# A change to a kernel

A Trainium2 kernel in Tile. Each change is traced through the code before it is run; then its result is given, and at the end why.

## The inputs

From the reference program:

~~~python
D_MODEL = 2048
BATCH = 1
SEQ = 256
DEPTH = 1
GRID_W = 64
NA_HEADS = 16
NA_HEAD_DIM = 64
NA_WIDTH = NA_HEADS * NA_HEAD_DIM
WIN_ROWS = 8
WIN_COLS = 16
F_GROUPS = 4
F_GROUP_DIM = 256
F_WIDTH = F_GROUPS * F_GROUP_DIM
MIX_IN_WIDTH = 3 * NA_WIDTH + F_WIDTH
N_BRANCHES = 2
N_GROUPS = 4
EXPERTS_PER_GROUP = 8
N_EXPERTS = N_GROUPS * EXPERTS_PER_GROUP
TOP_K = 2
D_EXPERT = 512
EXPERT_BLOCK = 128
N_MOD = 6
EPS = 1e-6
NEG_INF = -1e30
kernel_name = 'hybrid_na_fnet_hmoe_encoder'
_drawn_inputs = setup_inputs
def setup_inputs(seed: int = 0) -> dict:
    key = jax.random.key(seed)
    ks = jax.random.split(key, 24)
    L, D = DEPTH, D_MODEL
    return {
        'x': _normal(ks[0], (BATCH, SEQ, D), 1.0),
        'c': _normal(ks[1], (BATCH, D), 1.0),
        'norm1_g': 1.0 + _normal(ks[2], (L, D), 0.02),
        'norm2_g': 1.0 + _normal(ks[3], (L, D), 0.02),
        'ada_w': _normal(ks[4], (L, D, N_MOD * D), 0.5 * D ** -0.5),
        'ada_b': _normal(ks[5], (L, N_MOD * D), 0.02),
        'mix_in_w': _normal(ks[6], (L, D, MIX_IN_WIDTH), D ** -0.5),
        'na_rpb': _normal(ks[7], (L, NA_HEADS, 2 * WIN_ROWS - 1, 2 * WIN_COLS - 1), 0.1),
        'na_out_w': _normal(ks[8], (L, NA_WIDTH, D), NA_WIDTH ** -0.5),
        'fourier_out_w': _normal(ks[9], (L, F_WIDTH, D), F_WIDTH ** -0.5),
        'branch_gate_w': _normal(ks[10], (L, D, N_BRANCHES * D), D ** -0.5),
        'branch_gate_b': _normal(ks[11], (L, N_BRANCHES * D), 0.02),
        'mix_out_w': _normal(ks[12], (L, D, D), D ** -0.5),
        'router_group_w': _normal(ks[13], (L, D, N_GROUPS), D ** -0.5),
        'router_group_b': _normal(ks[14], (L, N_GROUPS), 0.01),
        'router_expert_w': _normal(ks[15], (L, D, N_EXPERTS), D ** -0.5),
        'router_expert_b': _normal(ks[16], (L, N_EXPERTS), 0.01),
        'expert_w_gate': _normal(ks[17], (L, N_EXPERTS, D, D_EXPERT), D ** -0.5),
        'expert_w_up': _normal(ks[18], (L, N_EXPERTS, D, D_EXPERT), D ** -0.5),
        'expert_w_down': _normal(ks[19], (L, N_EXPERTS, D_EXPERT, D), D_EXPERT ** -0.5),
        'final_g': 1.0 + _normal(ks[20], (D,), 0.02),
    }
def setup_inputs(seed=0):
    import zlib
    import numpy as np
    out = dict(_drawn_inputs(seed))
    spreads = {}
    factors = {'norm1_g': 8.0,
     'norm2_g': 6.378,
     'ada_b': 3.294,
     'na_rpb': 8.0,
     'branch_gate_b': 8.0,
     'router_group_b': 8.0,
     'router_expert_b': 8.0,
     'final_g': 2.879}
    for name, (base, spread) in spreads.items():
        noise = np.random.default_rng([zlib.crc32(name.encode()), seed]).standard_normal(out[name].shape)
        drawn = base * np.exp(spread * noise) if base else spread * noise
        out[name] = jnp.asarray(drawn.astype(out[name].dtype))
    for name, factor in factors.items():
        out[name] = (out[name] * factor).astype(out[name].dtype)
    return out
~~~

## The kernel

This version passes the check below. Parts that the changes do not touch are left out, as marked.

~~~python
from contextlib import ExitStack
import numpy as np
import concourse.bass as bass
import concourse.tile as tile
from concourse import mybir
F32 = mybir.dt.float32
F32R = mybir.dt.float32r
I32 = mybir.dt.int32
AF = mybir.ActivationFunctionType
OP = mybir.AluOpType
AX = mybir.AxisListType
P = 128
D = 2048
T = 256
KC = D // P
EPS = 1e-6
NEG = -1e30
NE = 32
CAP = 32
NQ = NE // 4
WIN = (0, 32, 96, 128)
C_ID, C_LT, C_ONE, C_SEL, C_SELR, C_IOTA, C_DESC, C_THR, C_END = (
    0, 128, 256, 384, 416, 452, 484, 516, 524)
V_SH1, V_SC1, V_SH2, V_SC2, V_N1, V_N2, V_GB = 0, 16, 32, 48, 64, 80, 96
# ... lines 25 to 37 left out
def dft_tables():
    n = np.arange(256)
    tok = (n % 4) * 64 + n // 4
    a = 2 * np.pi * ((n[:, None] * n[None, :]) % 256) / 256
    f = np.concatenate([np.cos(a)[:, :129], np.sin(a)[:, 1:128]], 1) / 16
    b = 2 * np.pi * ((tok[:, None] * tok[None, :]) % 256) / 256
    t = np.stack([f, np.cos(b) / 16, np.sin(b) / 16])
    t = t.reshape(3, 2, P, 256).transpose(2, 0, 1, 3)
    return np.ascontiguousarray(t.reshape(P, 3 * 512)).astype(np.float32)
def build(tc, A, out, dbg=None):
    nc = tc.nc
    PS = bass.MemoryType.PSUM
    dbg = dbg or {}
    def pool(name, side="left", bufs=1, space=None, **kw):
        es = ExitStack()
        if space is None:
            p = es.enter_context(tc.tile_pool(name=name, bufs=bufs, side=side, **kw))
        else:
            p = es.enter_context(tc.tile_pool(name=name, bufs=bufs, space=space, **kw))
        return p, es
    cp, _cp = pool("cp")
    wp, _wp = pool("wp", bufs=2 * NW)
    r0, _r0 = pool("r0", "right")
    acc, _acc = pool("acc", bufs=4, space=PS)
    att, _att = pool("att", space=PS)
    mp, _mp = pool("mp", bufs=2, space=PS)
    uid = [0]
    def nm(s):
        uid[0] += 1
        return f"{s}_{uid[0]}"
    def mps():
        return mp.tile([P, 512], F32, tag="m", name=nm("m"))
    def s4(shape, s, dt=F32):
        return r0.tile(shape, dt, tag="s4", bufs=6, name=nm(s))
    def a8(s, shape=(P, D)):
        return r0.tile(list(shape), F32, tag="a8", bufs=2, name=nm(s))
    def load(src):
        w = wp.tile([P, 1024], F32, tag="w", name=nm("w"))
        nc.sync.dma_start(w, src)
        return w
    def split(src, hi, lo):
        nc.scalar.copy(hi, src)
        nc.vector.tensor_tensor(lo, src, hi.bitcast(F32), op=OP.subtract)
    def split_w(w):
        hi, lo = s4([P, 1024], "hi", F32R), s4([P, 1024], "lo", F32R)
        split(w, hi, lo)
        return hi, lo
    def mm(ps, lhsT, rhs, start, stop):
        return nc.tensor.matmul(ps, lhsT, rhs, start=start, stop=stop, skip_group_check=True)
    def t_part(w, accs, hh, hl, kc0, first, last):
        hi, lo = split_w(w)
        for blk in range(4):
            ps = accs[blk // 2][:, blk % 2, :]
            for kj in range(2):
                kc = kc0 + kj
                c = slice(kj * 512 + blk * 128, kj * 512 + blk * 128 + 128)
                mm(ps, hi[:, c], hh(kc), first and kj == 0 and blk % 2 == 0, False)
                mm(ps, hi[:, c], hl(kc), False, False)
                mm(ps, lo[:, c], hh(kc), False, last and kj == 1)
    def n_part(w, accs, hh, hl, kc0, first, last):
        hi, lo = split_w(w)
        for tb in range(2):
            ps = accs[tb].rearrange("p a b -> p (a b)")
            t = slice(tb * P, tb * P + P)
            for kj in range(2):
                a, b = hh(kc0 + kj)[:, t], hl(kc0 + kj)[:, t]
# ... lines 104 to 107 left out
    def acc_tiles():
        return [acc.tile([P, 2, 256], F32, tag="acc", name=nm("acc")) for _ in range(2)]
    def rstd_of(pl, ss, n):
# ... lines 111 to 116 left out
        nc.vector.tensor_scalar(t, t, -0.5, 1.5, op0=OP.mult, op1=OP.add)
        nc.vector.tensor_tensor(r, r, t, op=OP.mult)
# ... lines 119 to 122 left out
    cst = cp.tile([P, C_END], F32, name="cst")
    c16 = cp.tile([16, P], F32, name="c16")
    vec = cp.tile([P, P], F32, name="vec")
    vecT = cp.tile([P, P], F32, name="vecT")
    condT = cp.tile([P, KC], F32, name="condT")
    wr = cp.tile([P, KC, 36], F32, name="wr")
    rb = cp.tile([1, 36], F32, name="rb")
    ident = cst[:, C_ID:C_ID + P]
    ones = cst[:, C_ONE:C_ONE + P]
    nc.scalar.dma_start(c16, A["c"])
    nc.scalar.dma_start(cst, A["cst"])
    nc.scalar.dma_start(vec, A["vec"])
    xt = [a8("xt") for _ in range(2)]
    for tb in range(2):
        nc.scalar.dma_start(xt[tb], A["x"][:, tb, :])
    nc.gpsimd.dma_start(wr, A["wr"])
    nc.gpsimd.dma_start(rb, A["rb"])
    ra, _ra = pool("ra", "right")
    rf, _rf = pool("rf", "right")
    mg, _mg = pool("mg")
    r1, _r1 = pool("r1")
# ... lines 144 to 155 stand in the diff
    def hhf(kc):
# ... lines 157 to 217 stand in the diff
            nc.vector.tensor_tensor(d, d, vecT[:, V_SH2:V_SH2 + 16], op=OP.add)
        else:
            nc.vector.scalar_tensor_tensor(d, d, 1.0, vecT[:, V_SC2:V_SC2 + 16], op0=OP.add, op1=OP.add)
            nc.vector.tensor_tensor(d, d, vecT[:, V_N2:V_N2 + 16], op=OP.mult)
        return d
    def ada_rows(a, dst):
        for cb in range(4):
            pr = mps()
# ... lines 226 to 246 stand in the diff
        for s in range(n):
            f(load(src[s]), acs, a, b, 2 * s, s == 0, s == n - 1)
            ada_some(ada)
        return acs
    qkv = {0: [ra.tile([P, 1024], F32, tag=t, name=nm(t)) for t in "qkv"]}
    us = [rf.tile([P, 1024], F32, name=nm("u")) for _ in range(2)]
    m = [mg.tile([P, 4, T], F32, tag="m", bufs=4, name=nm("m")) for _ in range(4)]
    first = [("t", A["mixw"][6], us[0], 1.0), ("t", A["mixw"][7], us[1], 1.0),
# ... lines 255 to 262 stand in the diff
    for tb in range(2):
        nc.scalar.activation(xTv[:, tb * D:tb * D + D], xt[tb], AF.Square, accum_out=ss1[:, tb:tb + 1])
    rs1 = rstd_of(xp, ss1, 2)
    for tb in range(2):
        nc.vector.tensor_scalar(xt[tb], xt[tb], rs1[:, tb:tb + 1], None, op0=OP.mult)
    for k2 in range(8):
        px = acc.tile([P, 512], F32, tag="acc", name=nm("px"))
        for i in range(2):
            for tb in range(2):
                kc = 2 * k2 + i
# ... lines 273 to 298 stand in the diff
    _xp.close()
    def sig(dst, src, c):
        nc.scalar.activation(dst, src, AF.Sigmoid, bias=vecT[:, V_GB + c:V_GB + c + 1])
    for s in range(4):
        for blk in range(4):
            sig(m[s][:, blk, :], m[s][:, blk, :], 16 + 4 * s + blk)
    gp_, _gp = pool("gp")
    def gate_section(s):
        acs = section("t", A["gatew"][s], hhf, hlf, 8)
        g = gp_.tile([P, 4, T], F32, tag="g", bufs=3, name=nm("g"))
        for blk in range(4):
            sig(g[:, blk, :], acs[blk // 2][:, blk % 2, :], 4 * s + blk)
        return g
    yp, _yp = pool("yp")
    yfh = yp.tile([P, 8, T], F32R, tag="h", name="yfh")
    yfl = yp.tile([P, 8, T], F32R, tag="l", name="yfl")
# ... lines 315 to 321 stand in the diff
    nc.vector.tensor_scalar(fl[:, 3], fl[:, 2].bitcast(F32), -1.0, None, op0=OP.mult)
    zh = rf.tile([P, 2, 258], F32R, name="zh")
    zl = rf.tile([P, 2, 258], F32R, name="zl")
    for z in (zh, zl):
        for c in (129, 257):
            nc.vector.memset(z[:, :, c:c + 1].bitcast(F32), 0.0)
    def three(ps, sh, sl, mh, ml, first, last):
        mm(ps, sh, mh, first, False)
        mm(ps, sh, ml, False, False)
        mm(ps, sl, mh, False, last)
    def fourier_group(g):
        uh = rf.tile([P, 2, T], F32R, tag="uh", bufs=1, name=nm("uh"))
        ul = rf.tile([P, 2, T], F32R, tag="ul", bufs=1, name=nm("ul"))
        split(us[g // 2][:, 512 * (g % 2):512 * (g % 2) + 512].rearrange("p (a b) -> p a b", a=2), uh, ul)
        pz = mps().rearrange("p (a b) -> p a b", a=2)
        for tb in range(2):
            t = slice(tb * P, tb * P + P)
            for kc in range(2):
                three(pz[:, tb, :], uh[:, kc, t], ul[:, kc, t], fh[:, 0, kc, :], fl[:, 0, kc, :], kc == 0, kc == 1)
        for a, b, o in ((0, 129, 0), (129, 256, 130)):
            split(pz[:, :, a:b], zh[:, :, o:o + b - a], zl[:, :, o:o + b - a])
        py = mps().rearrange("p (a b) -> p a b", a=2)
        for ch in range(2):
            c0 = slice(ch, ch + P)
            s0 = slice(129 + ch, 129 + ch + P)
# ... lines 347 to 354 left out
    for s in range(4):
        acs = section("t", A["fow"][s], lambda k: yfh[:, k, :], lambda k: yfl[:, k, :], 4)
# ... lines 357 to 365 left out
    def sel(b, j0, j1, sign, base):
        o = 64 * (b % 2)
        v = msk[o:o + 64, b // 2, 4 * j0:4 * j1].rearrange("p (j r) -> p j r", r=4)
        nc.gpsimd.affine_select(v, v, pattern=[[4 * sign, j1 - j0], [0, 4]], compare_op=OP.is_ge, fill=NEG,
                                base=base + 4 * sign * j0, channel_multiplier=-sign)
# ... lines 371 to 377 left out
    def qkv_section(half):
        q, k, v = qkv[half] = [ra.tile([P, 1024], F32, tag=t, name=nm(t)) for t in "qkv"]
        for i, (dst, kind) in enumerate(((q, "t"), (k, "t"), (v, "n"))):
            acs = section(kind, A["mixw"][3 * half + i], hhf, hlf, 8)
            for b in range(2):
                nc.scalar.activation(dst[:, 512 * b:512 * b + 512], acs[b].rearrange("p a b -> p (a b)"), AF.Copy,
                                     scale=0.125 if i == 0 else 1.0)
    def attention(half):
# ... lines 386 to 394 left out
        for i in range(4):
            bt = rb_.tile([P, 2, 2, P], F32, tag="bias", bufs=2, name=nm("bias"))
# ... lines 397 to 407 left out
            st = rb_.tile([P, 12], F32, tag="st", bufs=2, name=nm("st"))
            nc.vector.tensor_reduce(st[:, 0:4], sb, axis=AX.X, op=OP.max, negate=True)
            for u in range(4):
                nc.scalar.activation(sb[:, u, :], sb[:, u, :], AF.Exp, bias=st[:, u:u + 1],
                                     accum_out=st[:, 4 + u:5 + u])
# ... lines 413 to 419 left out
            po = mps()
# ... lines 421 to 435 left out
    for s in range(4):
        g = gna[s]
        acs = section("t", A["now"][s], lambda k: ath[:, k, :], lambda k: atl[:, k, :], 4)
# ... lines 439 to 441 left out
        for dst, t in ((mh, "mh"), (ml, "ml")):
            dst[s] = mt.tile([P, 4, T], F32R, name=nm(t))
# ... lines 444 to 454 left out
    x1p, _x1p = pool("x1p")
    x1 = x1p.tile([P, 2, D], F32, name="x1")
    nc.sync.dma_start(x1, A["x"])
    rt, _rt = pool("rt")
    wx2, _wx2 = pool("wx2", bufs=NW2)
# ... lines 460 to 463 left out
    pc = mps()
    for kc in range(KC):
        mm(pc[0:1, 0:36], B2[:, kc:kc + 1], wr[:, kc, :], kc == 0, kc == KC - 1)
    crow = rt.tile([1, 36], F32, name="crow")
    nc.vector.tensor_tensor(crow, pc[0:1, 0:36], rb, op=OP.add)
    pc = mps()
    mm(pc[:, 0:36], ones[0:1, :], crow, True, True)
    cbr = rt.tile([P, 36], F32, name="cbr")
    nc.vector.tensor_copy(cbr, pc[:, 0:36])
    plg = att.tile([P, 512], F32, tag="s", name="plg")
    ss2 = rt.tile([P, 2, 4], F32, name="ss2")
    g1r = res["g1"]
    warm = rt.tile([P, 1], F32, name="warm")
    def residual(cb, acs):
        c = slice(512 * cb, 512 * cb + 512)
        for tb in range(2):
            tmp = s4([P, 512], "t")
            nc.vector.tensor_tensor(tmp, acs[tb].rearrange("p a b -> p (a b)"), g1r[:, c], op=OP.mult)
            nc.vector.tensor_tensor(x1[:, tb, c], x1[:, tb, c], tmp, op=OP.add)
            nc.scalar.activation(tmp, x1[:, tb, c], AF.Square, accum_out=ss2[:, tb, cb:cb + 1])
    def router_part(cb):
        for pr in range(2):
            px = mps()
            for i in range(2):
                kc = 4 * cb + 2 * pr + i
                for tb in range(2):
                    nc.tensor.transpose(px[:, T * i + P * tb:T * i + P * tb + P],
                                        x1[:, tb, kc * P:kc * P + P], ident)
            xt2 = s4([P, 2, T], "x1t")
            nc.scalar.copy(xt2, px.rearrange("p (a b) -> p a b", a=2))
            for i in range(2):
                kc = 4 * cb + 2 * pr + i
                mm(plg[64 * i:64 * i + 36, 0:T], wra[:, kc, :], xt2[:, i, :], kc < 2, kc >= KC - 2)
    for cb in range(4):
# ... lines 498 to 512 stand in the diff
    for i in range(2):
        nc.vector.tensor_copy(lgs[64 * i:64 * i + 36, :], plg[64 * i:64 * i + 36, 0:T])
    sst = rt.tile([P, 2], F32, name="sst")
    nc.vector.tensor_reduce(sst, ss2, axis=AX.X, op=OP.add)
    rs2 = rstd_of(rt, sst, 2)
    pl = mps()
    for tb in range(2):
        mm(pl[:, 36 * tb:36 * tb + 36], lgs[:, tb * P:tb * P + P], cst[:, C_SELR:C_SELR + 36], True, True)
    lg = rt.tile([P, 2, 36], F32, name="lg")
    for tb in range(2):
        nc.vector.scalar_tensor_tensor(lg[:, tb, :], pl[:, 36 * tb:36 * tb + 36], rs2[:, tb:tb + 1], cbr,
                                       op0=OP.mult, op1=OP.add)
    show("lg", lg)
    el = lg[:, :, 0:32].rearrange("p t (g e) -> p t g e", g=4)
    gl = lg[:, :, 32:36]
    desc = cst[:, C_DESC:C_DESC + 32]
    def sm(shape, s):
        return rt.tile([P] + shape, F32, name=nm(s))
    def onehot(v, n, k):
        mx, eq, d, mi = sm([n], "mx"), sm([n, k], "eq"), sm([n, k], "dd"), sm([n], "mi")
        nc.vector.tensor_reduce(mx, v, axis=AX.X, op=OP.max)
        nc.vector.tensor_tensor(eq, v, mx[:, :, None].to_broadcast([P, n, k]), op=OP.is_equal)
        nc.vector.tensor_tensor(d, eq, desc[:, None, 0:k].to_broadcast([P, n, k]), op=OP.mult)
        nc.vector.tensor_reduce(mi, d, axis=AX.X, op=OP.max)
        nc.vector.tensor_tensor(eq, d, mi[:, :, None].to_broadcast([P, n, k]), op=OP.is_equal)
# ... lines 538 to 540 left out
    nc.vector.tensor_tensor(ge, gl, gm[:, :, None].to_broadcast([P, 2, 4]), op=OP.subtract)
    off, e1, e2 = sm([2, 4], "off"), sm([2, 32], "e1"), sm([2, 32], "e2")
    nc.vector.tensor_scalar(off, gh, -NEG, NEG, op0=OP.mult, op1=OP.add)
    nc.vector.tensor_tensor(e1.rearrange("p t (g e) -> p t g e", g=4), el,
                            off[:, :, :, None].to_broadcast([P, 2, 4, 8]), op=OP.add)
    h1, m1 = onehot(e1, 2, 32)
    nc.vector.scalar_tensor_tensor(e2, h1, 3 * NEG, e1, op0=OP.mult, op1=OP.add)
    h2, m2 = onehot(e2, 2, 32)
    ma, wt, wt2 = sm([2, 32], "ma"), sm([2, 32], "wt"), sm([2, 32], "wt2")
    nc.vector.tensor_tensor(ma, h1, h2, op=OP.add)
    prk = mps()
    mm(prk[:, 0:32], cst[:, C_LT:C_LT + P], ma[:, 0, :], True, True)
    mm(prk[:, 32:64], ones, ma[:, 0, :], True, False)
    mm(prk[:, 32:64], cst[:, C_LT:C_LT + P], ma[:, 1, :], False, True)
    rk, rkl = sm([2, 32], "rk"), sm([2, 32], "rkl")
    nc.vector.scalar_tensor_tensor(rk, prk[:, 0:64].rearrange("p (t e) -> p t e", t=2), 1.0, ma,
                                   op0=OP.add, op1=OP.mult)
    nc.vector.tensor_scalar(rk, rk, -1.0, None, op0=OP.add)
    nc.gpsimd.tensor_copy(rkl, rk)
    pcn = mps()
    mm(pcn[0:1, 0:32], ones[:, 0:1], ma[:, 0, :], True, False)
    mm(pcn[0:1, 0:32], ones[:, 0:1], ma[:, 1, :], False, True)
    cn = rt.tile([1, 48], F32, name="cn")
    nc.vector.tensor_copy(cn[:, 16:48], pcn[0:1, 0:32])
# ... lines 565 to 582 stand in the diff
            w = p.tile([P, 2048], F32, tag="w", name=nm("w"))
# ... lines 584 to 592 stand in the diff
        gr, gw = gt[:, 0], gt[:, 1]
        for tb in range(2):
            o = gw[:, tb].rearrange("p (e s) -> p e s", e=4)
            nc.vector.tensor_tensor(o, rank[:, tb, es, None].to_broadcast([P, 4, CAP]),
                                    cst[:, None, C_IOTA:C_IOTA + CAP].to_broadcast([P, 4, CAP]), op=OP.is_equal)
            nc.vector.tensor_scalar(gr[:, tb], gw[:, tb], rs2[:, tb:tb + 1], None, op0=OP.mult)
        hq = a8("hq", (P, KC, P))
        for k4 in range(4):
            ph = pe.tile([P, 4, P], F32, tag="ph", bufs=2, name=nm("ph"))
            for i in range(4):
                kc = 4 * k4 + i
                for tb in range(2):
                    mm(ph[:, i, :], x1[:, tb, kc * P:kc * P + P], gr[:, tb], tb == 0, tb == 1)
                if i % 2:
                    nc.vector.tensor_scalar(hq[:, kc, :], ph[:, i, :], A2[:, kc:kc + 1], B2[:, kc:kc + 1],
                                            op0=OP.mult, op1=OP.add)
                else:
                    nc.scalar.activation(hq[:, kc, :], ph[:, i, :], AF.Identity, bias=B2[:, kc:kc + 1],
                                         scale=A2[:, kc:kc + 1])
        return hq, gw
    def quad(q, hq, gw, base, get, tail=None):
        es = slice(4 * q, 4 * q + 4)
        for tb in range(2):
            o = gw[:, tb].rearrange("p (e s) -> p e s", e=4)
            nc.vector.tensor_tensor(o, o, wt[:, tb, es, None].to_broadcast([P, 4, CAP]), op=OP.mult)
        pt = pe.tile([P, 512], F32, tag="pt", bufs=1, name=nm("pt"))
        for tb in range(2):
            nc.tensor.transpose(pt[:, tb * P:tb * P + P], gw[:, tb], ident)
        gwt = s4([P, T], "gwt")
        nc.vector.tensor_copy(gwt, pt[:, 0:T])
        pg = pe.tile([P, 512], F32, tag="pg", bufs=1, name=nm("pg"))
        pu = pe.tile([P, 512], F32, tag="pu", bufs=1, name=nm("pu"))
        for s in range(KC):
            for u, ps in ((0, pg), (1, pu)):
# ... lines 627 to 634 stand in the diff
            nc.tensor.transpose(pt[:, kc * P:kc * P + P], at_[:, 1, kc * P:kc * P + P], ident)
# ... lines 636 to 642 stand in the diff
                for j in range(4):
# ... lines 644 to 657 stand in the diff
    w1, w2, ex = sm([2], "w1"), sm([2], "w2"), sm([2], "ex")
    nc.vector.tensor_tensor(ex, m2, m1, op=OP.subtract)
    nc.scalar.activation(ex, ex, AF.Exp)
    nc.vector.tensor_scalar(w1, ex, 1.0, None, op0=OP.add)
    nc.vector.reciprocal(w1, w1)
    nc.vector.tensor_tensor(w1, w1, gp, op=OP.mult)
    nc.vector.tensor_tensor(w2, w1, ex, op=OP.mult)
    nc.vector.tensor_tensor(wt, h1, w1[:, :, None].to_broadcast([P, 2, 32]), op=OP.mult)
    nc.vector.tensor_tensor(wt2, h2, w2[:, :, None].to_broadcast([P, 2, 32]), op=OP.mult)
    nc.vector.tensor_tensor(wt, wt, wt2, op=OP.add)
    show("wt", wt)
    g2r = rt.tile([P, D], F32, name="g2r")
    for cb in range(4):
        pr = pe.tile([P, 512], F32, tag="po", bufs=1, name=nm("pr"))
        mm(pr, ones, ada_state[3][:, 512 * cb:512 * cb + 512], True, True)
        nc.scalar.copy(g2r[:, 512 * cb:512 * cb + 512], pr)
    nc.gpsimd.tensor_copy(rkl, rk)
    nri = rt.tile([1, 1], I32, name="nri")
    nc.vector.tensor_reduce(cn[:, 0:1], cn[:, 16:48], axis=AX.X, op=OP.max)
    nc.vector.tensor_scalar(cn[:, 2:10], cst[0:1, C_THR:C_THR + 8], cn[:, 0:1], None, op0=OP.is_lt)
    nc.vector.tensor_reduce(cn[:, 1:2], cn[:, 2:10], axis=AX.X, op=OP.add)
# ... lines 679 to 717 stand in the diff
    c = np.ascontiguousarray
    x = g["x"][0].reshape(4, 64, D).transpose(1, 0, 2).reshape(2, P, D)
# ... lines 720 to 728 stand in the diff
                                 g["norm2_g"][0].reshape(16, P), g["branch_gate_b"][0].reshape(32, P)]))
    a["ada_b_row"] = c(ab.reshape(6, D)[[2, 5]])
    def sections(w):
        k, n = w.shape
        return c(w.reshape(k // 256, 2, P, n // 512, 512).transpose(3, 0, 2, 1, 4).reshape(n // 512, k // 256, P, 1024))
    s = sections(g["mix_in_w"][0])
    a["mixw"] = c(s[[0, 2, 4, 1, 3, 5, 6, 7]])
    a["gatew"] = sections(g["branch_gate_w"][0])
    a["now"] = sections(g["na_out_w"][0])
    f = g["fourier_out_w"][0].reshape(4, 2, P, D)
    a["fow"] = sections(np.stack([f[:, 0], f[:, 1, ::-1]], 1).reshape(1024, D))
    a["mow"] = sections(g["mix_out_w"][0])
    a["wr"] = c(np.concatenate([g["router_expert_w"][0], g["router_group_w"][0]], 1)
                .reshape(16, P, 36).transpose(1, 0, 2))
    a["rb"] = c(np.concatenate([g["router_expert_b"][0], g["router_group_b"][0]])[None])
    rpb = np.concatenate([g["na_rpb"][0], np.zeros((16, 15, 1), np.float32)], 2)
    b, cc, r = (v.reshape(-1) for v in np.meshgrid(np.arange(4), np.arange(16), np.arange(4), indexing="ij"))
    j, kr = (v.reshape(-1) for v in np.meshgrid(np.arange(32), np.arange(4), indexing="ij"))
    off = np.array([15, 7, 7, -1])[b]
    dc = j[None, :] - cc[:, None] + off[:, None]
    dc = np.where((dc >= 0) & (dc <= 30), dc, 31)
    dr = kr[None, :] - r[:, None] + 7
    t = rpb[:, dr, dc].reshape(8, 2, 2, P, P)
    a["rpb"] = c(t.transpose(0, 3, 1, 2, 4))
    eg = g["expert_w_gate"][0].reshape(8, 4, 16, P, 512)
    eu = g["expert_w_up"][0].reshape(8, 4, 16, P, 512)
    ed = g["expert_w_down"][0].reshape(8, 4, 4, P, 4, 512)
    exw = np.empty((8, 48, P, 4, 512), np.float32)
    exw[:, 0:32:2] = eg.transpose(0, 2, 3, 1, 4)
    exw[:, 1:32:2] = eu.transpose(0, 2, 3, 1, 4)
    exw[:, 32:] = ed.transpose(0, 4, 2, 3, 1, 5).reshape(8, 16, P, 4, 512)
    a["exw"] = exw.reshape(8, 48, P, 2048)
    a["fg"] = c(g["final_g"][None])
    return a
def kernel(**inputs):
    import concourse.bacc as bacc
    from concourse.bass_utils import run_bass_kernel_spmd
    nc = bacc.Bacc("TRN2", target_bir_lowering=False, num_devices=1)
# ... lines 767 to 773 stand in the diff
~~~

## The check

Each version is built for the chip and then run in the instruction-level simulator with its race detector on. The run must end, and the outputs must be finite and agree with the reference within bounds. A version can fail by a data race, a semaphore race, a deadlock, NaN or inf, wrong values, a read of memory that it has not written, or a refusal by the build. The simulator fills memory that was never written with NaN and refuses most reads of bytes that still belong to an earlier tile. Tile gives a tile its slot at its first write; tiles of one tag take their slots in the order in which the code first writes them, while other ready work may be reordered; a deadlock over slots is found when the kernel is built.

## Change 1, to the kernel above

~~~diff
--- before.py
+++ after.py
@@ -144,12 +144,18 @@
     hh = r1.tile([P, KC, T], F32R, name="hh")
     hl = r1.tile([P, KC, T], F32R, name="hl")
     xp, _xp = pool("xp")
-    condB = xp.tile([P, KC, 32], F32, name="condB")
+    condR = xp.tile([P, D], F32, name="condR")
+    for i in range(2):
+        crow = wp.tile([P, 1024], F32, tag="w", name=nm("crow"))
+        nc.sync.dma_start(crow[0:1, :], A["c"].rearrange("a b -> (a b)")[None, 1024 * i:1024 * i + 1024])
+        for j in range(2):
+            ps = acc.tile([P, 512], F32, tag="acc", name=nm("pc"))
+            mm(ps, ones[0:1, :], crow[0:1, 512 * j:512 * j + 512], True, True)
+            nc.scalar.activation(condR[:, 1024 * i + 512 * j:1024 * i + 512 * j + 512], ps, AF.Silu)
     nc.scalar.activation(c16, c16, AF.Silu)
     pt = mps()
     nc.tensor.transpose(pt[:, :16], c16, ident[:16, :16])
     nc.vector.tensor_copy(condT, pt[:, :16])
-    nc.vector.tensor_copy(condB, condT[:, :, None].to_broadcast([P, KC, 32]))
     pt = mps()
     nc.tensor.transpose(pt[:, :P], vec, ident)
     nc.vector.tensor_copy(vecT, pt[:, :P])
@@ -157,61 +163,53 @@
         return hh[:, kc, :]
     def hlf(kc):
         return hl[:, kc, :]
-    def mac(a, w, kc, first=False):
+    def dot(w, dst, kh):
+        nc.vector.scalar_tensor_tensor(w, w, 1.0, condR[:, 1024 * kh:1024 * kh + 1024], op0=OP.mult, op1=OP.mult,
+                                       accum_out=dst)
+    def mac(a, w, kc, first):
         if first:
             nc.vector.tensor_scalar(a, w, condT[:, kc:kc + 1], None, op0=OP.mult)
         else:
             nc.vector.scalar_tensor_tensor(a, w, condT[:, kc:kc + 1], a, op0=OP.mult, op1=OP.add)
-    def col_sums(a, n, lhsT, pl):
+    def modulation(dst, parts, k, vs, vc, vn):
+        bi = [vecT[:, v + k.start:v + k.stop] for v in (vs, vc, vn)]
+        nc.vector.tensor_tensor(dst, parts[:, :, :, 0], parts[:, :, :, 1], op=OP.add)
+        nc.vector.tensor_tensor(dst[:, 0], dst[:, 0], bi[0], op=OP.add)
+        nc.vector.scalar_tensor_tensor(dst[:, 1], dst[:, 1], 1.0, bi[1], op0=OP.add, op1=OP.add)
+        nc.vector.tensor_tensor(dst[:, 1], dst[:, 1], bi[2], op=OP.mult)
+    ada1_q = [(pr, i, u, kh) for pr in range(8) for i in range(2) for u in range(2) for kh in range(2)]
+    ada1_n = len(ada1_q)
+    ada1_parts = {}
+    def ada1_some(n):
+        for _ in range(min(n, len(ada1_q))):
+            pr, i, u, kh = ada1_q.pop(0)
+            if (i, u, kh) == (0, 0, 0):
+                ada1_parts[pr] = xp.tile([P, 2, 2, 2], F32, tag="ap", bufs=2, name=nm("ap"))
+            dot(load(A["ada1"][u, 2 * pr + i, kh]), ada1_parts[pr][:, u, i, kh:kh + 1], kh)
+            if (i, u, kh) == (1, 1, 1):
+                h_pair(pr)
+    def h_pair(pr):
+        k = slice(2 * pr, 2 * pr + 2)
+        ab = xp.tile([P, 2, 2], F32, tag="ab", bufs=2, name=nm("ab"))
+        modulation(ab, ada1_parts.pop(pr), k, V_SH1, V_SC1, V_N1)
+        hf = s4([P, 2, T], "hf")
+        nc.vector.tensor_scalar(hf[:, 0, :], xT[:, 2 * pr, :], ab[:, 1, 0:1], ab[:, 0, 0:1], op0=OP.mult, op1=OP.add)
+        nc.scalar.activation(hf[:, 1, :], xT[:, 2 * pr + 1, :], AF.Identity, bias=ab[:, 0, 1:2], scale=ab[:, 1, 1:2])
+        split(hf, hh[:, k, :], hl[:, k, :])
+    def col_sums(a, n):
         ps = mps()
         for j in range(4):
-            mm(ps[32 * j:32 * j + 32, 0:n], lhsT[:, 0:32], a[:, n * j:n * j + n], True, True)
+            mm(ps[32 * j:32 * j + 32, 0:n], ones[:, 0:32], a[:, n * j:n * j + n], True, True)
         t = s4([P, n], "cs")
         nc.scalar.copy(t, ps[:, 0:n])
         pt = mps()
         for i in range(n // P):
             nc.tensor.transpose(pt[:, P * i:P * i + P], t[:, P * i:P * i + P], ident)
         return pt[:, 0:n].rearrange("p (i j r) -> p j i r", j=4, r=32)[:, :, :, 0]
-    ada1_acc = {}
-    def ada1_step(p, kc):
-        w = load(A["ada1"][p, kc])
-        if p == 0:
-            if kc == 0:
-                ada1_acc[p] = [mps(), mps()]
-            for part in range(2):
-                j = kc % 4
-                mm(ada1_acc[p][part][32 * j:32 * j + 32, :], condB[:, kc, :], w[:, 512 * part:512 * part + 512],
-                   kc < 4, kc >= KC - 4)
-        else:
-            if kc == 0:
-                ada1_acc[p] = xp.tile([P, 1024], F32, tag="a1", bufs=1, name=nm("a1"))
-            mac(ada1_acc[p], w, kc, kc == 0)
-    def h_piece(p):
-        a = ada1_acc.pop(p)
-        if p == 0:
-            t = xp.tile([P, 1024], F32, tag="a1", bufs=1, name=nm("a1"))
-            nc.scalar.copy(t[:, 0:512], a[0])
-            nc.vector.tensor_copy(t[:, 512:1024], a[1])
-            a = t
-        cs = col_sums(a, 256, cst[:, C_SEL:C_SEL + 32] if p == 0 else ones, xp)
-        ab = xp.tile([P, 2, 4], F32, tag="ab", bufs=2, name=nm("ab"))
-        abv = ab.rearrange("p a (b c) -> p (a b) c", c=2)
-        bi = [vecT[:, v + 4 * p:v + 4 * p + 4] for v in (V_SH1, V_SC1, V_N1)]
-        nc.vector.tensor_copy(abv, cs)
-        nc.vector.tensor_tensor(ab[:, 0], ab[:, 0], bi[0], op=OP.add)
-        nc.vector.scalar_tensor_tensor(ab[:, 1], ab[:, 1], 1.0, bi[1], op0=OP.add, op1=OP.add)
-        nc.vector.tensor_tensor(ab[:, 1], ab[:, 1], bi[2], op=OP.mult)
-        hf = s4([P, 4, T], "hf")
-        for i in range(4):
-            nc.vector.tensor_scalar(hf[:, i, :], xT[:, 4 * p + i, :], ab[:, 1, i:i + 1], ab[:, 0, i:i + 1],
-                                    op0=OP.mult, op1=OP.add)
-            if i % 2:
-                k = slice(4 * p + i - 1, 4 * p + i + 1)
-                split(hf[:, i - 1:i + 1, :], hh[:, k, :], hl[:, k, :])
     ada_q = [(part, kc, hf) for part in (2, 1, 0, 3) for kc in range(KC) for hf in range(2)]
     ada_state, res = {}, {}
     def ada_cols(a, part):
-        cs = col_sums(a, 512, ones, cp)
+        cs = col_sums(a, 512)
         d = cp.tile([P, 16], F32, name=nm("ab2"))
         nc.vector.tensor_copy(d.rearrange("p (j i) -> p j i", j=4), cs)
         if part == 1:
@@ -226,21 +224,26 @@
             mm(pr, ones, a[:, 512 * cb:512 * cb + 512], True, True)
             nc.scalar.copy(dst[:, 512 * cb:512 * cb + 512], pr)
         return dst
-    def ada_some(n):
-        for _ in range(min(n, len(ada_q))):
-            part, kc, hf = ada_q.pop(0)
-            if (kc, hf) == (0, 0):
-                a = ada_state[part] = a8("ada")
-                if part in (0, 3):
-                    nc.gpsimd.memset(a, 0.0)
-                    nc.sync.dma_start(a[0:1, :], A["ada_b_row"][part // 3:part // 3 + 1, :])
+    def ada_load():
+        part, kc, hf = ada_q.pop(0)
+        if (kc, hf) == (0, 0):
+            a = ada_state[part] = a8("ada")
+            if part in (0, 3):
+                nc.gpsimd.memset(a, 0.0)
+                nc.sync.dma_start(a[0:1, :], A["ada_b_row"][part // 3:part // 3 + 1, :])
+        w = load(A["ada2"][part, kc, hf])
+        def go():
             a = ada_state[part]
-            mac(a[:, 1024 * hf:1024 * hf + 1024], load(A["ada2"][part, kc, hf]), kc, kc == 0 and part in (1, 2))
+            mac(a[:, 1024 * hf:1024 * hf + 1024], w, kc, kc == 0 and part in (1, 2))
             if (kc, hf) == (KC - 1, 1):
                 if part == 0:
                     res["g1"] = ada_rows(a, a8("g1r"))
                 elif part in (1, 2):
                     res[part] = ada_cols(a, part)
+        return go
+    def ada_some(n):
+        for _ in range(min(n, len(ada_q))):
+            ada_load()()
     def section(kind, src, a, b, n, ada=1):
         acs = acc_tiles()
         f = t_part if kind == "t" else n_part
@@ -255,8 +258,6 @@
              ("t", A["mixw"][0], qkv[0][0], 0.125), ("t", A["mixw"][1], qkv[0][1], 1.0),
              ("n", A["mixw"][2], qkv[0][2], 1.0)]
     first += [("t", A["gatew"][4 + s], m[s].rearrange("p a b -> p (a b)"), 1.0) for s in range(4)]
-    for kc in range(KC):
-        ada1_step(0, kc)
     ss1 = xp.tile([P, 2], F32, name="ss1")
     xT = xp.tile([P, KC, T], F32, name="xT")
     xTv = xT.rearrange("p k t -> p (k t)")
@@ -273,26 +274,31 @@
                 nc.tensor.transpose(px[:, T * i + P * tb:T * i + P * tb + P], xt[tb][:, kc * P:kc * P + P], ident)
         pv = px.rearrange("p (a b) -> p a b", a=2)
         (nc.scalar.copy if k2 % 2 else nc.vector.tensor_copy)(xT[:, 2 * k2:2 * k2 + 2, :], pv)
-    h_piece(0)
+    ada1_some(8)
+    at_u, mp_u = att.tile([P, 2, 512], F32, tag="s", name="at_u"), [mps(), mps()]
+    fixed = [[x.rearrange("p (a b) -> p a b", a=2) for x in v] for v in ((at_u[:, 0], at_u[:, 1]), mp_u)]
+    count = 0
     for p in range(4):
-        nxt = [(p + 1, kc) for kc in range(KC)] if p < 3 else []
-        for si, (kind, src, dst, scale) in enumerate(first):
-            acs = acc_tiles()
-            for s in range(2):
-                f = t_part if kind == "t" else n_part
-                f(load(src[2 * p + s]), acs, hhf, hlf, 4 * p + 2 * s, s == 0, s == 1)
-                i = 2 * si + s
-                for _ in range((16 * i + 16) // 14 - 16 * i // 14 if p < 3 else 0):
-                    if nxt:
-                        ada1_step(*nxt.pop(0))
-                        if not nxt:
-                            h_piece(p + 1)
-                if p == 3:
-                    ada_some(1)
+        order = [(si, s) for s in range(2) for si in range(4)] + [(si, s) for si in range(4, 9) for s in range(2)]
+        opened = {}
+        for si, s in order:
+            kind, src, dst, scale = first[si]
+            if s == 0:
+                opened[si] = fixed[si] if si < 2 else acc_tiles()
+            acs = opened[si]
+            st, en = (p == 0 or si > 1) and s == 0, (p == 3 or si > 1) and s == 1
+            (t_part if kind == "t" else n_part)(load(src[2 * p + s]), acs, hhf, hlf, 4 * p + 2 * s, st, en)
+            count += 1
+            want = 8 + 2 * count if count <= 4 else 16 + (count - 4 + LEAD) * 16 // 18
+            ada1_some(want - (ada1_n - len(ada1_q)))
+            if not ada1_q:
+                ada_some(1)
+            if not en:
+                continue
             for b in range(2):
                 o = dst[:, 512 * b:512 * b + 512]
                 i = acs[b].rearrange("p a b -> p (a b)")
-                if p == 0:
+                if p == 0 or si < 2:
                     nc.scalar.activation(o, i, AF.Copy, scale=scale)
                 else:
                     nc.vector.scalar_tensor_tensor(o, i, scale, o, op0=OP.mult, op1=OP.add)
@@ -315,7 +321,8 @@
     fh = rf.tile([P, 4, 2, 256], F32R, name="fh")
     fl = rf.tile([P, 4, 2, 256], F32R, name="fl")
     for i, c in ((0, 1024), (2, 512)):
-        fr = load(A["dft"][:, 512 * i:512 * i + 1024])
+        fr = wp.tile([P, 1024], F32, tag="w", name=nm("fr"))
+        nc.sync.dma_start(fr[:, 0:c], A["dft"][:, 512 * i:512 * i + c])
         n = c // 512
         split(fr[:, 0:c].rearrange("p (a b c) -> p a b c", a=n, b=2), fh[:, i:i + n], fl[:, i:i + n])
     nc.vector.tensor_scalar(fh[:, 3], fh[:, 2].bitcast(F32), -1.0, None, op0=OP.mult)
@@ -498,15 +505,19 @@
         acs = acc_tiles()
         for s in range(8):
             n_part(load(A["mow"][cb, s]), acs, mhf, mlf, 2 * s, s == 0, s == 7)
-            ada_some(1)
+            i = 8 * cb + s
+            ada_some((i + 1) * PACE // 32 - i * PACE // 32)
             if s == 4 and cb:
                 router_part(cb - 1)
             if s == 4 and cb == 1:
                 nc.scalar.activation(warm, ones[:, 0:1], AF.Sqrt)
+        if cb == 3:
+            late = [ada_load() for _ in range(len(ada_q))]
+            for _ in range(min(LATE, len(late))):
+                late.pop(0)()
         residual(cb, acs)
     router_part(3)
     show("x1", x1)
-    ada_some(2 * KC)
     _mt.close()
     lgs = rt.tile([P, T], F32, name="lgs")
     nc.gpsimd.memset(lgs, 0.0)
@@ -565,18 +576,16 @@
     _mp.close()
     _att.close()
     _acc.close()
-    ac, _ac = pool("ac", "right")
-    x2 = ac.tile([P, 2, D], F32, name="x2")
     wx3, _wx3 = pool("wx3", "right", bufs=NW3)
+    wx4, _wx4 = pool("wx4", "right", bufs=2)
     pe, _pe = pool("pe", space=PS)
-    def ring(parts):
-        r = []
-        for i in range(max(n for _, n in parts)):
-            r += [p for p, n in parts if i < n]
-        pos = [0]
+    def ring(parts, once=()):
+        r = [p for p, n in parts for _ in range(n)]
+        todo = r + [p for p, n in once for _ in range(n)]
         def get(src):
-            p = r[pos[0] % len(r)]
-            pos[0] += 1
+            if not todo:
+                todo.extend(r)
+            p = todo.pop(0)
             if p is wp:
                 ws = [load(src[:, 1024 * i:1024 * i + 1024]) for i in range(2)]
                 return [ws[j // 2][:, 512 * (j % 2):512 * (j % 2) + 512] for j in range(4)]
@@ -584,9 +593,8 @@
             nc.sync.dma_start(w, src)
             return [w[:, 512 * j:512 * j + 512] for j in range(4)]
         return get
-    ring_get = ring([(wp, NW), (wx2, NW2), (wx3, NW3)])
+    ring_get = ring([(wx2, NW2), (wp, NW), (wx3, NW3)], [(wx4, 2)])
     loop_get = ring([(wx3, NW3)])
-    ahead_get = ring([(wp, NW), (wx2, NW2)])
     def gather(q, rank):
         es = slice(4 * q, 4 * q + 4)
         gt = s4([P, 2, 2, P], "gt")
@@ -627,8 +635,16 @@
                 w = get(A["exw"][q, 2 * s + u])
                 for j in range(4):
                     mm(ps[32 * j:32 * j + 32, :], hq[:, s, 32 * j:32 * j + 32], w[j], s == 0, s == KC - 1)
+        if base is x1:
+            _wx4.close()
+            ac, es_ac = pool("ac", "right")
+            late_x2.append((ac.tile([P, 2, D], F32, name="x2"), es_ac))
+        x2 = late_x2[0][0]
+        base = base if base is x1 else x2
         at_ = s4([P, 2, 512], "act")
         nc.scalar.activation(at_[:, 0], pg, AF.Silu)
+        if tail is not None:
+            nc.scalar.activation(warm, at_[:, 0, 0:1], AF.Sqrt, bias=1.0, scale=0.0)
         nc.vector.tensor_tensor(at_[:, 1], at_[:, 0], pu, op=OP.mult)
         pt = pe.tile([P, 512], F32, tag="pt", bufs=1, name=nm("pt"))
         for kc in range(4):
@@ -636,7 +652,6 @@
         aT = s4([P, 512], "aT")
         nc.scalar.copy(aT, pt)
         for cb in range(4):
-            c = slice(512 * cb, 512 * cb + 512)
             pd = pe.tile([P, 512], F32, tag="pd", bufs=2, name=nm("pd"))
             for kc in range(4):
                 w = get(A["exw"][q, 32 + 4 * cb + kc])
@@ -644,14 +659,23 @@
                     mm(pd[32 * j:32 * j + 32, :], aT[:, kc * P + 32 * j:kc * P + 32 * j + 32],
                        w[j], kc == 0, kc == 3)
             yb = s4([P, 512], "yb")
-            nc.vector.tensor_tensor(yb, pd, g2r[:, c], op=OP.mult)
-            for tb in range(2):
-                po = pe.tile([P, 512], F32, tag="po", bufs=1, name=nm("po"))
-                mm(po, gwt[:, tb * P:tb * P + P], yb, True, True)
-                nc.vector.tensor_tensor(x2[:, tb, c], base[:, tb, c], po, op=OP.add)
-                if tail is not None:
-                    tail(tb, cb, c)
+            n = 512 if tail is None or cb < 3 else 256
+            for i in range(512 // n):
+                l, c = slice(n * i, n * i + n), slice(512 * cb + n * i, 512 * cb + n * i + n)
+                nc.vector.tensor_tensor(yb[:, l], pd[:, l], g2r[:, c], op=OP.mult)
+                for tb in range(2):
+                    if tail is None:
+                        po = pe.tile([P, 512], F32, tag="po", bufs=1, name=nm("po"))
+                    else:
+                        po = pe.tile([P, 512], F32, tag="ph", bufs=2, name=nm("po"))
+                    mm(po[:, 0:n], gwt[:, tb * P:tb * P + P], yb[:, l], True, True)
+                    nc.vector.tensor_tensor(x2[:, tb, c], base[:, tb, c], po[:, 0:n], op=OP.add)
+                    if tail is not None:
+                        tail(x2, tb, cb + i, c, cb < 3)
+    late_x2 = []
     hg = gather(0, rk)
+    for go in late:
+        go()
     nc.scalar.activation(ge, ge, AF.Exp)
     nc.vector.tensor_reduce(gsum, ge, axis=AX.X, op=OP.add)
     nc.vector.reciprocal(gp, gsum)
@@ -679,39 +703,58 @@
     nc.vector.tensor_copy(nri, cn[:, 1:2])
     show("rk", rk)
     for q in range(NQ - 1):
-        quad(q, *hg, x1 if q == 0 else x2, ring_get)
-        if q + 1 < NQ - 1:
-            hg = gather(q + 1, rk)
-    ahead = [ahead_get(A["exw"][NQ - 1, i]) for i in range(NW + NW2)]
+        quad(q, *hg, x1 if q == 0 else None, ring_get)
+        hg = gather(q + 1, rk)
+    fg = wx2.tile([P, D], F32, tag="w", name="fg")
+    last_ring = ring([(wx2, NW2 - 1), (wp, NW), (wx3, NW3)])
+    ahead = [last_ring(A["exw"][NQ - 1, i]) for i in range(NW + NW2 - 1)]
     def last_get(src):
-        return ahead.pop(0) if ahead else ring_get(src)
+        return ahead.pop(0) if ahead else last_ring(src)
+    for j in range(2):
+        fgr = s4([P, 1024], "fgr")
+        nc.scalar.dma_start(fgr[0:1, :], A["fg"][:, 1024 * j:1024 * j + 1024])
+        for i in range(2):
+            pr = pe.tile([P, 512], F32, tag="po", bufs=1, name=nm("pr"))
+            mm(pr, ones[0:1, :], fgr[0:1, 512 * i:512 * i + 512], True, True)
+            nc.scalar.copy(fg[:, 1024 * j + 512 * i:1024 * j + 512 * i + 512], pr)
     nr = nc.values_load(nri[0:1, 0:1], min_val=1, max_val=8)
     with tc.For_i(1, nr) as _:
         nc.vector.tensor_scalar(rkl, rkl, -float(CAP), None, op0=OP.add)
         for q in range(NQ):
-            quad(q, *gather(q, rkl), x2, loop_get)
-    ss3 = rt.tile([P, 2, 4], F32, name="ss3")
-    fg = rt.tile([P, D], F32, name="fg")
-    nc.scalar.dma_start(fg, A["fg"].to_broadcast([P, D]))
-    def tail(tb, cb, c):
-        nc.scalar.activation(s4([P, 512], "sq"), x2[:, tb, c], AF.Square, accum_out=ss3[:, tb, cb:cb + 1])
-        if cb < 3:
+            quad(q, *gather(q, rkl), None, loop_get)
+    ss3 = rt.tile([P, 2, 5], F32, name="ss3")
+    def tail(x2, tb, i, c, gain):
+        n = c.stop - c.start
+        nc.scalar.activation(s4([P, 512], "sq")[:, 0:n], x2[:, tb, c], AF.Square, accum_out=ss3[:, tb, i:i + 1])
+        if gain:
             nc.gpsimd.tensor_tensor(x2[:, tb, c], x2[:, tb, c], fg[:, c], op=OP.mult)
-    quad(NQ - 1, *gather(NQ - 1, rk), x2, last_get, tail)
+    quad(NQ - 1, *hg, None, last_get, tail)
+    x2, _ac = late_x2[0]
     sst = rt.tile([P, 2], F32, name="sst3")
     nc.vector.tensor_reduce(sst, ss3, axis=AX.X, op=OP.add)
     rs3 = rstd_of(rt, sst, 2)
-    c = slice(0, 1536)
-    nc.scalar.activation(x2[:, 0, c], x2[:, 0, c], AF.Copy, scale=rs3[:, 0:1])
-    nc.vector.tensor_scalar(x2[:, 1, c], x2[:, 1, c], rs3[:, 1:2], None, op0=OP.mult)
-    c = slice(1536, D)
-    for tb in (1, 0):
-        nc.vector.scalar_tensor_tensor(x2[:, tb, c], x2[:, tb, c], rs3[:, tb:tb + 1], fg[:, c], op0=OP.mult,
-                                       op1=OP.mult)
-        (nc.sync if tb else nc.scalar).dma_start(out[:, tb, :], x2[:, tb, :])
-    for e in (_pe, _wx3, _ac, _wx2, _rt, _x1p, _r0, _wp, _cp):
+    def scaled(e, tb, c):
+        if e is nc.scalar:
+            e.activation(x2[:, tb, c], x2[:, tb, c], AF.Copy, scale=rs3[:, tb:tb + 1])
+        elif c.start < 1536:
+            e.tensor_scalar(x2[:, tb, c], x2[:, tb, c], rs3[:, tb:tb + 1], None, op0=OP.mult)
+        else:
+            e.scalar_tensor_tensor(x2[:, tb, c], x2[:, tb, c], rs3[:, tb:tb + 1], fg[:, c], op0=OP.mult, op1=OP.mult)
+    c0, c1, c2 = slice(0, 1024), slice(1024, 1536), slice(1536, D)
+    scaled(nc.vector, 1, c0)
+    nc.sync.dma_start(out[:, 1, c0], x2[:, 1, c0])
+    scaled(nc.scalar, 0, c0)
+    nc.sync.dma_start(out[:, 0, c0], x2[:, 0, c0])
+    scaled(nc.vector, 1, c1)
+    scaled(nc.vector, 1, c2)
+    nc.sync.dma_start(out[:, 1, 1024:D], x2[:, 1, 1024:D])
+    scaled(nc.scalar, 0, c1)
+    scaled(nc.vector, 0, c2)
+    nc.sync.dma_start(out[:, 0, 1024:D], x2[:, 0, 1024:D])
+    for e in (_pe, _ac, _wx3, _wx2, _rt, _x1p, _r0, _wp, _cp):
         e.close()
-NW, NW2, NW3 = 5, 5, 2
+NW, NW2, NW3 = 5, 6, 2
+LEAD, PACE, LATE = 2, 8, 4
 def arrays_of(inp):
     g = {k: np.asarray(v) for k, v in inp.items()}
     a = {}
@@ -720,9 +763,9 @@
     a["x"] = c(x.transpose(1, 0, 2))
     a["c"] = c(g["c"].reshape(16, P))
     a["cst"] = const_table()
-    a["dft"] = np.concatenate([dft_tables(), np.zeros((P, 512), np.float32)], 1)
+    a["dft"] = dft_tables()
     ada = g["ada_w"][0]
-    a["ada1"] = c(ada[:, :2 * D].reshape(16, P, 2, 4, 512).transpose(3, 0, 1, 2, 4).reshape(4, 16, P, 1024))
+    a["ada1"] = c(ada[:, :2 * D].reshape(2, 1024, 2, 16, P).transpose(2, 3, 0, 4, 1))
     a["ada2"] = c(ada[:, 2 * D:].reshape(16, P, 4, 2, 1024).transpose(2, 0, 3, 1, 4))
     ab = g["ada_b"][0].reshape(6, 16, P)
     a["vec"] = c(np.concatenate([ab[0], ab[1], ab[3], ab[4], g["norm1_g"][0].reshape(16, P),
@@ -767,7 +810,7 @@
     arrays = arrays_of(inputs)
     aps = {k: nc.dram_tensor(k, v.shape, F32, kind="ExternalInput").ap() for k, v in arrays.items()}
     out = nc.dram_tensor("out", (P, 2, D), F32, kind="ExternalOutput").ap()
-    with tile.TileContext(nc) as tc:
+    with tile.TileContext(nc, schedule_with_timeline_sim=True) as tc:
         build(tc, aps, out)
     r = run_bass_kernel_spmd(nc, [arrays], core_ids=[0]).results[0]["out"]
     return np.ascontiguousarray(r.transpose(1, 0, 2).reshape(64, 4, D).transpose(1, 0, 2).reshape(1, T, D))
~~~

### Trace

**Step 1. Hunks in order.**
- condB goes. condR [P,2048] comes from two `wp` rows, `acc` PSUM and Silu.
- ada1 becomes `dot` partial sums in `ap` [P,2,2,2], with `modulation` and `h_pair`. `col_sums` always uses `ones`.
- `ada_some` splits into `ada_load` and `go`.
- Sections 0 and 1 accumulate over all four p in `at_u` (tag "s") and two `mps()`.
- The `dft` table loses its padding.
- The `mow` loop is paced, and `late` loads are held over.
- `ac` opens inside quad 0 after `_wx4.close()`, and the ring order changes.
- The quad tail is split. The last gather and `fg` move before the `For_i`.
- Output is in four DMAs. NW2 is 6, ada1 has a new layout, and a scheduler flag is set.

**Step 2. condR.** Is every element written? i and j give columns 0, 512, 1024, 1536, each 512 wide. `ones[0:1, :]` times `crow[0:1, ...]` reads row 0 only, which the DMA fills. One [P,512] fp32 output is one bank, and `start` is True. Row-major flattening of (16,P) is the original c. `condT` is still written for `mac`.

**Step 3. ada1 layout.** `reshape(2, 1024, 2, 16, P).transpose(2, 3, 0, 4, 1)` gives [u, chunk, kh, p, k], so `A["ada1"][u, 2 * pr + i, kh]` is [P,1024] with the output feature on the partition. condR's half `1024 * kh` matches. The sum lands in `[:, u, i, kh]`, and `parts[..., 0] + parts[..., 1]` gives [P,u,i], with u=0 the shift and u=1 the scale. The bias slices are two wide. `accum_out` is taken as a sum; the Trainium skill notes an accumulator for fused multiply and reduce, but does not spell out this op's form.

**Step 4. Is hh written before t_part reads it?** Pass p, slice s needs pair 2p+s, thus 8(2p+s+1) dots.
- p=0: `ada1_some(8)` makes pair 0. After count 4, want is 16, so pair 1 precedes s=1.
- p=1: count 18 gives 16+256//18=30, need 24. Count 22 gives 16+320//18=33, need 32.
- p=2: count 36 gives 46, need 40. Count 40 gives 16+608//18=49, need 48.
- p=3: count 54 gives 62, need 56. Count 56 already gives 16+864//18=64, so all is done before count 58.

The thinnest margin is one dot. xT is complete before the first `h_pair`.

**Step 5. Held PSUM.** Both `mp` slots are held through the loop; does anything else call `mps()` there? `ada_some(1)` starts at count 56, giving 17 calls up to 72. `ada_cols` needs the 32nd, so no. Sections 2 and 3 hold four `acc` tiles. Section 2 is evacuated at its s=1, and section 4 then takes its slots. Banks are acc 4, mp 2, `at_u` 2, eight in all. The start flag for si<2 is only at p=0, s=0, and `blk % 2 == 0` clears each bank once; later matmuls accumulate. Evacuation is once, at p=3, as a plain copy. Section 4 ("n") and the gates keep their start per p. No other group shares these banks.

**Step 6. Space in the first phase.** Formed from printed tiles:
- cp about 6.3 KB, wp 40960, r0 40960, ra 12288, rf about 32800.
- mg 16384, r1 32768, xp about 24700.

The sum is about 207100 bytes, against about 208 KiB. Left-out lines might add tiles to ra or rf. xp itself grew by 8192+64−2048−4096 = 2112. Printed lines fit.

**Step 7. Late loads.** 17 calls in the loop, then sections: gates 32, fow 16, qkv 24, now 16, so 105 if all use the default; `mow` adds PACE=8. 15 remain. `wp` has 10 slots, so does load 10 to 14 block? Load k waits for mac k−10. Macs 0 to 3 are issued at once by LATE=4. Load 14 waits for mac 4, which follows `gather(0, rk)`, and that gather uses no `wp` tile and no `sync` DMA. No cycle. Part 3 completes before g2r reads `ada_state[3]`, and its `go` uses no PSUM, so the closed `mp` does not matter.

**Step 8. a8 slots.** g1r and ada3 occupy two. hq(0) takes g1r's after the last residual, and hq(1) takes ada3's after g2r. Before the loop hq(7) stays live, leaving one slot for the loop's hq, each released by its own quad's matmuls. s4 has six: the held gt leaves five, enough for gt, gwt, at_, aT and yb.

**Step 9. wx4 and x2.** The first `todo` is 6+5+2+2 = 15 entries, the last two in wx4; quad 0's gate/up loop asks for 32, so both are used and refills exclude wx4. It closes at the top of the right stack, and `ac` (16 KB, the same as 2×8 KB) opens there. x2 is written for all c and tb in quad 0 from `x1`; later quads pass None and read x2. The final close order has `_ac` before `_wx3`. wx2's extra 8 KB matches the fg that left `rt`; ss3 adds 32 bytes once padded.

**Step 10. fg.** Its slot comes at its first copy, after ten `ahead` gets: five wx2, five wp pairs. Five plus fg is six, equal to NW2, and `last_ring` uses only five of wx2. The loop takes only wx3. No block.

**Step 11. Tail.** `pe` banks: ph 2, pt, pg, pu, pd 2, po = 8; the tail po reuses "ph". For cb=3 the two halves write ss3 columns 3 and 4, so all five are written before the reduce. Columns below 1536 get the gain from gpsimd on SBUF x2; the rest in `scaled` with fg. The four DMAs cover both tb fully. `warm` computes sqrt(0·x+1) on a written column. Its `bias=1.0` is a constant operand; no printed line shows a refusal.

**Step 12. dft.** c=1024 from 0, and c=512 from 1024 to 1536, the exact table width.

**Step 13. Weighing.** No certain fault was met. Remaining risks are the space total with hidden tiles, the accumulator form of `dot`, and the scheduler flag. The riskiest new access is `hh` at count 22, 40 and 58, closed by `want = 8 + 2 * count if count <= 4 else 16 + (count - 4 + LEAD) * 16 // 18`. The forecast is that it passes.

Verdict before the run: it passes the check (chance of passing: 77 in 100).

### Result

The version deadlocked.

~~~text
DeadlockException: Deadlock detected!
Tile w_2412_13701 (needed by I-13702, InstDMACopy from kernel.py::76) is waiting for a slot of tag 'w' of pool 'wp' (bufs=10); all of that tag's slots are held by w_1769_10338, w_1770_10340, w_1771_10342, w_1772_10344, w_1773_10346, w_1774_10348, w_1775_10350, w_1776_10352, w_1777_10354, w_1778_10356.
Tile w_2407_13671 (needed by I-13672, InstDMACopy from kernel.py::593) is waiting for a slot of tag 'w' of pool 'wx2' (bufs=6); all of that tag's slots are held by fg_10327, w_1764_10328, w_1765_10330, w_1766_10332, w_1767_10334, w_1768_10336.
Tile gt_1785_10401 (needed by I-10388, BassTileLoopBlock from kernel.py::721) is waiting for a slot of tag 's4' of pool 'r0' (bufs=6); only 1 of that tag's slots is held (by gt_1758_10269), but this control-flow block can't start until as many are free as its body uses.
If the tiles on a line above must be live at the same time, raise bufs= for their tag or give some of them another tag.
  line 813, in kernel: with tile.TileContext(nc, schedule_with_timeline_sim=True) as tc:
~~~

## Trying a fix

The `s4` line of the message is the root: `BassTileLoopBlock` needs as many free slots as its body uses, and `gt_1758` holds one of six. One quad of the body writes `gt`, `gwt`, `at_`, `aT` and four `yb`, so the body likely claims all six; five are free. The change sets this off by `hg = gather(q + 1, rk)` without its guard: at q = 6 it writes the last quad's `gt`, read only after the loop. Its `hq` likewise holds one of two `a8` slots, which eight `hq` tiles rotate through. The `wp` and `wx2` lines follow: ten and five prefetched weights plus `fg` wait for readers behind the blocked loop. Both gathered tiles must be written after the loop. More `bufs` would need a further 4 KB (`s4`) or 8 KB (`a8`) per partition for each slot added.

~~~diff
--- before.py
+++ after.py
@@ -705,5 +705,6 @@
     for q in range(NQ - 1):
         quad(q, *hg, x1 if q == 0 else None, ring_get)
-        hg = gather(q + 1, rk)
+        if q + 1 < NQ - 1:
+            hg = gather(q + 1, rk)
     fg = wx2.tile([P, D], F32, tag="w", name="fg")
     last_ring = ring([(wx2, NW2 - 1), (wp, NW), (wx3, NW3)])
@@ -729,5 +730,5 @@
         if gain:
             nc.gpsimd.tensor_tensor(x2[:, tb, c], x2[:, tb, c], fg[:, c], op=OP.mult)
-    quad(NQ - 1, *hg, None, last_get, tail)
+    quad(NQ - 1, *gather(NQ - 1, rk), None, last_get, tail)
     x2, _ac = late_x2[0]
     sst = rt.tile([P, 2], F32, name="sst3")
~~~

With the last `gather` behind the loop, quad 6 and the `fgr` copies release every `s4` and `a8` slot before the block starts. The weights held across it lie in `wp` and `wx2`, which the body does not use; `loop_get` has `wx3` free. No tile is added, so the space total stays. The remaining risk is a fault that the build error hid: the `accum_out` sum in `dot`, a race under the new schedule, or wrong values. Chance of passing: 80 in 100.

The patched version passed the check.

The pass confirms that keeping the last `gather` off the loop's entry cures the block; the patched version was not run on a chip. The `a8` part was not tested alone. It gives up gathering for the last quad before the loop. Five free slots of `s4` were too few and six were enough, so the block needs all six of them here. "Both gathered tiles must be written after the loop" is too strong: the message also offers other tags. "read only after the loop" is false: `gather` itself reads `gr`, half of `gt`.

## Why change 1 failed

The deciding rule is in the message: a loop block starts only when as many slots of a tag are free as its body uses, here all six of `s4`, so a tile of that tag written before the loop and read after it, but not used in it, counts against the body for the whole loop. The kernel before the change was protected by `if q + 1 < NQ - 1:` and by gathering for `NQ - 1` after the loop.

On a chip. The build stops while the instructions are being ordered, so no program exists and nothing reaches a chip.

The trace in hindsight. Step 8 went wrong. It saw the held tile and closed on "The held gt leaves five, enough for gt, gwt, at_, aT and yb", and likewise allowed "one slot for the loop's hq". It assumed that a loop body draws slots one at a time like straight code, and counted one `yb`, though `yb = s4([P, 512], "yb")` runs four times a quad.

The printed code hinted at the limit: `loop_get = ring([(wx3, NW3)])` keeps the loop off the pools whose slots the `ahead` loads hold, and the removed `if q + 1 < NQ - 1:` kept `gt` and `hq` from living across it.

Step 10's "No block" stands for the tags it counts: the patched version also holds `fg` and the `ahead` loads across the loop and passes. The counts in steps 4, 5 and 7 stand on recount, except that step 4's thinnest margin is zero, not one dot: at p=0 the second slice needs 16 dots and count 4 gives exactly 16, which is still enough. Step 13 took over the error of step 8, so its list of remaining risks leaves out the loop's entry.

To carry over. When a change makes a tile live across a Tile loop, check every tag the body uses against the slots still held at its entry: the message shows the block needs its whole count free before it starts.
